# A change to a kernel

A Trainium2 kernel in raw Bass. Each change is traced through the code before it is run; then its result is given, and at the end why.

## The inputs

From the reference program:

~~~python
D_MODEL = 1024
BATCH = 1
SEQ = 512
DEPTH = 2
ATTN_HEAD_DIM = 64
ATTN_HEADS = D_MODEL // 128
ATTN_KV_HEADS = ATTN_HEADS // 4
ROPE_DIM = ATTN_HEAD_DIM // 4
ROPE_THETA = 500000.0
WINDOW = 128
ATTN_BLOCK = 128
MLSTM_HEAD_DIM = 128
MLSTM_HEADS = D_MODEL // 256
MLSTM_CHUNK = 64
CONV_WIDTH = 4
N_EXPERTS = 16
N_GROUPS = 4
EXPERTS_PER_GROUP = N_EXPERTS // N_GROUPS
TOP_K = 2
D_FF_EXPERT = D_MODEL // 2
MOE_BLOCK = 256
EPS = 1e-6
ATTN_Q_W = ATTN_HEADS * ATTN_HEAD_DIM
ATTN_KV_W = ATTN_KV_HEADS * ATTN_HEAD_DIM
MLSTM_W = MLSTM_HEADS * MLSTM_HEAD_DIM
IN_WIDTHS = (ATTN_Q_W, ATTN_KV_W, ATTN_KV_W, 2 * MLSTM_W, MLSTM_W, MLSTM_HEADS, MLSTM_HEADS, MLSTM_W, D_MODEL, D_MODEL)
D_IN = ATTN_Q_W + 2 * ATTN_KV_W + 4 * MLSTM_W + 2 * MLSTM_HEADS + 2 * D_MODEL
kernel_name = "hybrid_swa_mlstm_grouped_moe_trunk"
~~~

The reference program's inputs, by name, type and shape:

~~~text
x: float32 [1, 512, 1024]
c: float32 [1, 1024]
positions: int32 [1, 512]
ada_w: float32 [2, 1024, 6144]
ada_b: float32 [2, 6144]
norm_mix_w: float32 [2, 1024]
norm_ffn_w: float32 [2, 1024]
w_in: float32 [2, 1024, 4872]
b_igate: float32 [2, 4]
b_fgate: float32 [2, 4]
q_norm_w: float32 [2, 64]
k_norm_w: float32 [2, 64]
sinks: float32 [2, 8]
conv_w: float32 [2, 4, 1024]
conv_b: float32 [2, 1024]
mlstm_norm_w: float32 [2, 512]
w_attn_up: float32 [2, 512, 1024]
w_mlstm_up: float32 [2, 512, 1024]
w_out: float32 [2, 1024, 1024]
router_w: float32 [1024, 16]
router_bias: float32 [16]
w_gate: float32 [2, 16, 1024, 512]
w_up: float32 [2, 16, 1024, 512]
w_down: float32 [2, 16, 512, 1024]
~~~

## The kernel

This version passes the check below. Parts that the changes do not touch are left out, as marked.

~~~python
from contextlib import ExitStack
import numpy as np
import concourse.bass as bass
from concourse import mybir
ALU = mybir.AluOpType
ACT = mybir.ActivationFunctionType
F32 = mybir.dt.float32
BF16 = mybir.dt.bfloat16
I32 = mybir.dt.int32
U32 = mybir.dt.uint32
AX = mybir.AxisListType
P = 128
# ... lines 13 to 15 left out
MB = 64
RING = 6
BUF = 3
# ... lines 19 to 22 left out
def group_order(NT, NH, HM):
# ... lines 24 to 42 left out
    for j in range(8):
        if j >= 2:
            o += [("gb", j)]
# ... lines 46 to 53 stand in the diff
          router_w, router_bias, w_gate, w_up, w_down, out):
    _, S, D = x.shape
    DEPTH = ada_w.shape[0]
    NT = S // P
    KD = D // P
# ... lines 59 to 63 left out
    HM = b_igate.shape[1]
    DM = 128
    E = router_w.shape[1]
    NG = 4
    EG = E // NG
    F = w_gate.shape[3]
# ... lines 70 to 81 stand in the diff
            return ctx.enter_context(nc.sbuf_tensor(name, shape, dt))
        ring = sb("weight_ring", [P, RING, 4096])
        xs = sb("x_tokens", [P, NT, D])
        regA = sb("regA", [P, NT * D])
        hT = sb("h_features", [P, KD, S])
        regB = sb("regB", [P, 6 * S])
        regP = sb("regP", [P, 2 * 2 * 512])
        regU = sb("regU", [P, 2 * 516])
        vaug = sb("mlstm_v_and_one", [P, NT, HM, DM + 1])
        merged = sb("merged_features", [P, KD, S])
        xn = regA[:, :].rearrange("p (i d) -> p i d", i=NT)
# ... lines 93 to 109 left out
        rt = regP[:, 0:1024]
# ... lines 111 to 117 left out
        mflat = merged[:, :, :].rearrange("p a b -> p (a b)")
        small = mflat[:, 0:D]
        squares = hT[:, 0:2, :].rearrange("p a b -> p (a b)")
        head_squares = mflat[:, 1024:2048]
        xg = [mflat[0:MB, 0:D], mflat[MB:2 * MB, 0:D]]
        xT = mflat[:, 1024:1024 + KD * MB].rearrange("p (k r) -> p k r", k=KD)
        hsil = mflat[:, 1536:2048]
# ... lines 125 to 131 stand in the diff
        as8 = lambda ap: ap.rearrange("p (k n) -> p k n", k=KD)
        gate_w = [as8(ring[:, 1, :]), as8(ring[:, 3, :]), hT[:, :, :]]
        up_w = [as8(ring[:, 0, :]), as8(ring[:, 4, :]), as8(regA[:, :])]
        down_w = [[ring[:, 2, D * k:D * k + D] for k in range(FC)],
                  [regB[:, D * k:D * k + D] for k in range(FC - 1)] + [vflat[:, 0:D]],
# ... lines 137 to 142 stand in the diff
            return buf[:, 512 * (n % 2):512 * (n % 2) + 512]
        ident = sb("ident", [P, P])
# ... lines 145 to 149 left out
        fold = sb("fold16", [P, E])
        cz = sb("c_padded", [P, KD, 32])
        rwz = sb("router_padded", [P, KD, 32])
        cosr = sb("cos", [P, NT, HALF])
        sinr = sb("sin", [P, NT, HALF])
# ... lines 155 to 163 stand in the diff
        A2 = sb("scale2", [P, KD])
        wmc = sb("mlstm_norm_half", [P, HM])
        g1bc = sb("g1_rows", [P, D])
# ... lines 167 to 173 left out
        rs = sb("rstd", [P, 16])
# ... lines 175 to 178 left out
        colR = sb("gate_cols", [P, NT, 4, HM])
# ... lines 180 to 185 stand in the diff
        ps = [ctx.enter_context(nc.psum_tensor(f"bank{b}", [P, 512], F32)) for b in range(8)]
        pj = ps[0:2]
        att_s = [ps[2], ps[3]]
        att_t = [ps[4], ps[5]]
        mix_sems, moe_sems = [], []
        def lsem(name):
            s = ctx.enter_context(nc.semaphore(name))
            mix_sems.append(s)
            return s
        def esem(name):
            s = ctx.enter_context(nc.semaphore(name))
            moe_sems.append(s)
            return s
        def gsem(name):
            return ctx.enter_context(nc.semaphore(name))
# ... lines 201 to 209 stand in the diff
        head_sq, head_ask, head_pow, head_xn, head_step = (gsem(n) for n in (
            "head_sq", "head_ask", "head_pow", "head_xn", "head_step"))
        yg_in = [[gsem(f"yg_in{k}_{i}") for i in range(NT)] for k in range(2)]
        w_dn = [gsem(f"w_down{p}") for p in range(BUF)]
        HELD = [len(range(p, E, BUF)) for p in range(BUF)]
        item_in = {n: lsem(f"{n}_in") for n in ("q", "kv", "mqk0", "mqk1", "mv", "mo", "ga0", "ga1", "ya", "yb",
                                                "gb0", "gb1", "wo0", "wo1")}
# ... lines 217 to 223 stand in the diff
        pj_free = [lsem("pj_free0"), lsem("pj_free1")]
        dve_step, pow_ask, pow_done = (lsem(n) for n in ("dve_step", "pow_ask", "pow_done"))
        xn_ready, qk_ready, qk_sq = lsem("xn_ready"), lsem("qk_ready"), lsem("qk_sq")
        s_ready, s_read, m_ready, e_ready, p_norm, pt_ready, pt_evac, o_ready, o_evac = (lsem(n) for n in (
            "s_ready", "s_read", "m_ready", "e_ready", "p_norm", "pt_ready", "pt_evac", "o_ready", "o_evac"))
        rows_ready = lsem("rows_ready")
        gates_f, stack_zero = lsem("gates_f"), lsem("stack_zero")
        ma_ready, ma_act, w_ready, mb_ready, ic_ready, c_upd, hm_ready = (lsem(n) for n in (
# ... lines 232 to 237 stand in the diff
                              "ht_ready", "ht_evac", "y_ready", "y_taken"))
        w_gu = [esem(f"w_gate_up{p}") for p in range(BUF)]
        DN = (16, 32, 16)
        out_done, passed = gsem("out_done"), gsem("passed")
# ... lines 242 to 259 left out
        def of(w, l, e):
            return w.rearrange("l e (k p) f -> (l e) p k f", p=P)[bass.ds(l * E + e, 1)].rearrange("a p k f -> p (a k) f")
        def of_pairs(w, l, e):
            return w.rearrange("l e (m p r) f -> (l e) p m (r f)", p=P, r=2)[bass.ds(l * E + e, 1)].rearrange("a p m n -> p (a m) n")
        def paired(cols, k):
            c0 = 2 * P * (k // 2)
            return cols[:, c0:c0 + 2 * P].rearrange("t (p r) -> t r p", r=2)[:, k % 2, :]
        def blocks_through(eng, e):
            return eng.value_load(tabs[0:1, bass.ds(e + 32, 1)], min_val=1, max_val=MAXB)
        def through(eng, name, i):
            eng.wait_ge(pj_ready, GI[(name, i)] + 1)
        def arrived(eng, name):
            eng.wait_ge(item_in[name], 16)
        def ready(eng, name, i=0):
            g = GI[(name, i)]
            eng.wait_ge(pj_ready, g + 1)
            return pj[g % 2], pj_free[g % 2]
        def h1_bank(i, half):
            return ps[4 + 2 * (i % 2) + half]
        def wait_reg(eng, sem, value):
            eng.wait_ge(sem, value)
            eng.sem_inc(passed, 1)
# ... lines 282 to 322 left out
        block = ctx.enter_context(nc.Block())
        @block.sync
        def _(sp):
# ... lines 326 to 329 left out
            def load(l, name):
                dst, src = item(l, name)
# ... lines 332 to 337 stand in the diff
                load(0, name)
            sp.wait_ge(zeroed, 1)
            param_spreads(sp, 0)
# ... lines 341 to 347 stand in the diff
                    ahead, c_ = STREAM[n]
# ... lines 349 to 351 left out
                sp.dma_start(g2bc[0:64, :], lay(ada_b, l)[:, 5 * D:5 * D + 512].to_broadcast([64, 512])).then_inc(g2_in, 16)
                sp.dma_start(g2bc[64:P, :], lay(ada_b, l)[:, 5 * D + 512:6 * D].to_broadcast([64, 512])).then_inc(g2_in, 16)
                sp.dma_start(xsave.rearrange("(i p) d -> p i d", p=P), xs[:, :, :]).then_inc(x_kept, 16)
                sp.wait_ge(head_sum, HEAD_ADA)
                for name in ("mqk0", "mqk1", "mv", "mo"):
# ... lines 357 to 366 stand in the diff
                for done in moe_sems:
                    sp.sem_clear(done)
                sp.sem_inc(moe_cleared, 1)
# ... lines 370 to 383 left out
                through(sp, "ga", 7)
                load(l, "gb1")
                def load_gate(p, e):
# ... lines 387 to 396 stand in the diff
                summed(sp, 3)
                load_ada(5)
                through(sp, "hmT", NT - 1)
                load(l, "wo0")
                for n in range(6, len(STREAM) - 1):
# ... lines 402 to 405 left out
                    if n == 9:
                        through(sp, "gb", 3)
                        load_gate(1, 1)
                summed(sp, 9)
# ... lines 410 to 425 stand in the diff
                for done in mix_sems:
                    sp.sem_clear(done)
                sp.sem_inc(mix_cleared, 1)
# ... lines 429 to 445 left out
        def _(pool):
            po = nc.gpsimd
            n_const = [0]
            def pc_link(ins):
                n_const[0] += 1
                ins.then_inc(pool_const, 1)
                pool.wait_ge(pool_const, n_const[0])
# ... lines 453 to 460 stand in the diff
            po.memset(mask[:, :], 0.0)
            po.memset(maskT[:, :], 0.0)
            pc_link(po.memset(nhalf[:, :], -0.5))
            po.affine_select(out=ident[:, :], in_=ident[:, :], compare_op=ALU.not_equal, fill=1.0, base=0,
                             pattern=[[-1, P]], channel_multiplier=1)
            po.affine_select(out=mask[:, 0:P], in_=mask[:, 0:P], compare_op=ALU.is_gt, fill=NEG, base=0,
                             pattern=[[1, P]], channel_multiplier=-1)
            po.affine_select(out=mask[:, P:256], in_=mask[:, P:256], compare_op=ALU.is_ge, fill=NEG, base=0,
                             pattern=[[-1, P]], channel_multiplier=1)
            po.affine_select(out=maskT[:, :], in_=maskT[:, :], compare_op=ALU.is_ge, fill=NEG, base=0,
                             pattern=[[1, P]], channel_multiplier=-1)
            po.affine_select(out=triu[:, :], in_=onesb[:, :], compare_op=ALU.is_gt, fill=0.0, base=0,
                             pattern=[[1, P]], channel_multiplier=-1)
            for k in range(1, 8):
# ... lines 475 to 481 stand in the diff
                po.tensor_tensor(dst, src, nhalf[:, 0:w], ALU.pow).then_inc(pow_done, 1)
            def head_power(t):
                for i in range(NT):
                    wait_head(pool, head_sq, t, NT, i + 1)
                    po.tensor_scalar(ss[:, i:i + 1], ss[:, i:i + 1], 1.0 / D, EPS, ALU.mult, ALU.add).then_inc(head_ask, 1)
                    wait_head(pool, head_ask, t, NT, i + 1)
                    po.tensor_tensor(rs[:, i:i + 1], ss[:, i:i + 1], nhalf[:, 0:1], ALU.pow).then_inc(head_pow, 1)
            head_power(0)
            pool.sem_inc(moe_done, 1)
            with pool.Fori(0, DEPTH) as l:
                start_layer(pool, l)
                pool.wait_ge(h1_ready, 2 * NT)
                po.memset(rstack[:, :], 0.0).then_inc(stack_zero, 1)
# ... lines 495 to 497 left out
                    power(5 + i, fin[:, 8:12], fin[:, 4:8])
# ... lines 499 to 539 stand in the diff
                pool.sem_inc(moe_done, 1)
        @block.scalar
        def _(act):
            ac = nc.scalar
            act.dma_start(xs[:, :, :], x.rearrange("a (i p) d -> p (a i) d", p=P)).then_inc(x_in, 16)
            act.wait_ge(c_cols, 1)
            ac.activation(cz[:, :, 0], ps[2][:, 0:KD], ACT.Silu).then_inc(act_const, 1)
            def square(t, i):
                ac.activation(head_squares, xs[:, i, :], ACT.Square, accum_out=ss[:, i:i + 1]).then_inc(head_sq, 1)
# ... lines 549 to 579 left out
            with act.Fori(0, DEPTH) as l:
# ... lines 581 to 647 left out
                for s in range(16):
                    if s < 8:
                        conv_act(s)
                        if s == 0:
# ... lines 652 to 659 stand in the diff
                        i = s - 12
                        bank, free = ready(act, "mo", i)
                        ac.activation(mo_t[:, i, :], bank[:, :], ACT.Tanh, scale=0.5).then_inc(free, 1)
# ... lines 663 to 708 left out
                for j in range(8):
                    bank, free = ready(act, "gb", j)
                    if j >= 2:
# ... lines 712 to 730 stand in the diff
                nb1 = ac.value_load(tabs[0:1, 48:49], min_val=E - 1, max_val=MAXB - 1)
                def xt_act():
                    for k in range(0, KD, 2):
# ... lines 734 to 741 stand in the diff
                    ac.activation(hxT[:, :, :].rearrange("p k r -> p (k r)"), ps[4][:, 0:FC * MB], ACT.Copy).then_inc(ht_evac, 1)
# ... lines 743 to 760 stand in the diff
                    act.wait_ge(gu_ready, b + 2)
# ... lines 762 to 777 stand in the diff
# ... lines 778 to 788 left out
        def _(pe):
# ... lines 790 to 828 left out
            with pe.Fori(0, DEPTH) as l:
                start_layer(pe, l)
                def take(name, i=0):
                    g = GI[(name, i)]
                    if g >= 2:
                        pe.wait_ge(pj_free[g % 2], g // 2)
                    return pj[g % 2]
# ... lines 836 to 1001 left out
                for i in range(NT):
# ... lines 1003 to 1006 left out
                    ins.then_inc(pj_ready, 1)
                for j in range(8):
                    if j >= 2:
                        feature_group("gb", j, hT, 8, 512)
                    if j == 0:
                        for g in (GI[("hmT", NT - 1)], GI[("hmT", NT - 2)]):
                            pe.wait_ge(pj_free[g % 2], g // 2 + 1)
# ... lines 1014 to 1019 stand in the diff
                            arrived(pe, "wo0")
# ... lines 1021 to 1052 stand in the diff
                    for j in range(i):
                        te.matmul(bank[:, E * i:E * i + E], onesb[:, :], Mb[:, j, :], start=(j == 0), stop=False)
                    te.matmul(bank[:, E * i:E * i + E], triu[:, :], Mb[:, i, :], start=(i == 0), stop=True)
# ... lines 1056 to 1061 stand in the diff
                nb1 = te.value_load(tabs[0:1, 48:49], min_val=E - 1, max_val=MAXB - 1)
                def x_transposes(p):
# ... lines 1064 to 1066 left out
                    ins.then_inc(xt_ready, 1)
# ... lines 1068 to 1084 left out
                def in_buffer(e, products, sems, each, held):
                    def there(p):
                        wait_reg(pe, sems[p], l * (held[p] * each[p]) + (e // BUF) * each[p] + each[p])
# ... lines 1088 to 1090 left out
                    with pe.Else():
                        with pe.If(e % BUF == 1):
                            there(1)
                        with pe.Else():
                            there(2)
                pe.wait_ge(xg_in[0], 16)
                x_transposes(0)
                pe.wait_ge(xt_evac_a, 1)
                pe.wait_ge(xt_evac_d, 1)
                pe.wait_ge(w_gu[0], 32)
                gate_up(0)
                pe.wait_ge(xg_in[1], 16)
                x_transposes(1)
                h_transposes(0)
                with pe.Fori(0, nb1) as b:
                    e1 = te.value_load(tabs[0:1, bass.ds(b + 1, 1)], min_val=0, max_val=E - 1)
                    e0 = te.value_load(tabs[0:1, bass.ds(b, 1)], min_val=0, max_val=E - 1)
                    pe.wait_ge(xt_evac_a, b + 2)
                    pe.wait_ge(xt_evac_d, b + 2)
                    in_buffer(e1, gate_up, w_gu, (32, 32, 32), (0, 0, 0))
                    with pe.If(b % 2 == 0):
                        wait_reg(pe, xg_in[0], (b // 2) * 16 + 32)
                        x_transposes(0)
                    with pe.Else():
                        wait_reg(pe, xg_in[1], (b // 2) * 16 + 32)
                        x_transposes(1)
                    pe.wait_ge(ht_evac, b + 1)
                    pe.wait_ge(y_taken, b + 1)
                    in_buffer(e0, down, w_dn, DN, HELD)
                    h_transposes(b + 1)
                pe.wait_ge(ht_evac, nb)
                pe.wait_ge(y_taken, nb)
                last = (E - 1) % BUF
                wait_reg(pe, w_dn[last], (l + 1) * (HELD[last] * DN[last]))
# ... lines 1125 to 1129 left out
        def _(dve):
# ... lines 1131 to 1203 left out
            with dve.Fori(0, DEPTH) as l:
                n = [0]
                asks = [0]
                def link(ins):
                    n[0] += 1
                    ins.then_inc(dve_step, 1)
                    dve.wait_ge(dve_step, n[0])
# ... lines 1211 to 1358 left out
                for s in range(16):
# ... lines 1360 to 1367 left out
                        att_pt(s - 5)
# ... lines 1369 to 1375 stand in the diff
                    link(ve.tensor_tensor(argm[:, h, :].rearrange("p (i t) -> p i t", t=P), bank[:, :].rearrange("p (i t) -> p i t", t=P),
                                          maskT[:, :].unsqueeze(1).to_broadcast([P, NT, P]), ALU.add))
# ... lines 1378 to 1442 left out
                for j in range(8):
                    bank, free = ready(dve, "yb", j)
                    g = GI[("gb", j)]
                    dve.wait_ge(pj_free[g % 2], g // 2 + 1)
# ... lines 1447 to 1449 left out
                    if N_HALVED + 1 + j < len(STREAM):
# ... lines 1451 to 1476 stand in the diff
                link(ve.reciprocal(s_, s_))
# ... lines 1478 to 1537 left out
                ve.sem_inc(routed, 1)
                link(ve.tensor_reduce(lo, by_token(ms), AX.X, ALU.add))
# ... lines 1540 to 1553 stand in the diff
                    link(ve.tensor_reduce(wsel[:, k, :], by_token(big), AX.X, ALU.add))
# ... lines 1555 to 1558 left out
                nb = ve.value_load(tabs[0:1, 47:48], min_val=E, max_val=MAXB)
# ... lines 1560 to 1628 left out
~~~

## The check

Each version is built for the chip and then run in the instruction-level simulator with its race detector on. The run must end, and the outputs must be finite and agree with the reference within bounds. A version can fail by a data race, a semaphore race, a deadlock, NaN or inf, wrong values, a read of memory that it has not written, or a refusal by the build. The simulator fills memory that was never written with NaN and refuses most reads of bytes that still belong to an earlier tile. The race detector takes semaphore waits and drains, with what follows from them, as order. Queue order serves between TensorE's matmuls and transposes, except in the row-tile case below; on another engine it does not order a compute instruction's write after an earlier compute instruction's read, whatever the distance. It also counts as data races, when nothing orders them, two engines on one PSUM bank and 32-partition quadrant, reads included; two matmuls from different row tiles of one tiling mode into one bank and quadrant; and two Pool instructions in which different Q7 cores both read or both write the same 16 partitions, the cores being counted from each operand's start partition. A wait on an engine's compute instruction covers its earlier compute instructions. Most reads of SBUF or PSUM bytes last written under another tensor's name are refused, padding included.

## Change 1, to the kernel above

~~~diff
--- before.py
+++ after.py
@@ -46,8 +46,7 @@
         o += [("yb", j)]
     for i in range(NT):
         o += [("wo", 2 * i), ("wo", 2 * i + 1)]
-    o += [("h2T", k) for k in range(8)]
-    o += [("rl", 0), ("lg", 0), ("rank", 0)]
+    o += [("rank", 0)]
     return {name: n for n, name in enumerate(o)}
 def trunk(nc, x, c, positions, ada_w, ada_b, norm_mix_w, norm_ffn_w, w_in, b_igate, b_fgate,
           q_norm_w, k_norm_w, sinks, conv_w, conv_b, mlstm_norm_w, w_attn_up, w_mlstm_up, w_out,
@@ -70,12 +69,12 @@
     FC = F // P
     assert (S, D, HD, HQ, HM, E, F) == (512, 1024, 64, 8, 4, 16, 512)
     MAXB = (2 * S + E * (MB - 1)) // MB
-    ROWS = ((MAXB + 3) * MB + P - 1) // P * P
     AQ, AK, MQK, MV, MI, MF, MO, GA, GB = 0, 512, 768, 1792, 2304, 2308, 2312, 2824, 3848
     assert GB + D == w_in.shape[2]
     GI = group_order(NT, HM, HM)
     KSCALE = DM ** -0.5 / 4.0
-    xd = nc.dram_tensor("expert_rows", [ROWS, D], F32).ap()
+    yd = nc.dram_tensor("expert_results", [MAXB * MB, D], F32).ap()
+    xlin = nc.dram_tensor("token_rows", [S, D], F32).ap()
     xsave = nc.dram_tensor("x_kept", [S, D], F32).ap()
     with ExitStack() as ctx:
         def sb(name, shape, dt=F32):
@@ -125,7 +124,6 @@
         hx = mflat[0:MB, 2048:2560]
         hxT = mflat[:, 2560:2560 + FC * MB].rearrange("p (k r) -> p k r", k=FC)
         yb = mflat[:, 3072:3584]
-        zeros = vaug[:, :, :, :].rearrange("p a b c -> p (a b c)")[:, 0:D]
         rows4 = mflat[0:HM, D:D + 6 * S].rearrange("p (r t) -> p r t", r=6)
         yg = [hT[:, :, :].rearrange("p a b -> p (a b)").rearrange("p (i d) -> p i d", i=NT), xn]
         vflat = vaug[:, :, :, :].rearrange("p a b c -> p (a b c)")
@@ -137,6 +135,13 @@
                   [ring[:, 5, D * k:D * k + D] for k in range(FC)]]
         head_w = [as8(ring[:, 0, :]), as8(ring[:, 1, :]), as8(ring[:, 2, :]), hT[:, :, :]]
         ada_home = {"x": as8(xs[:, :, :].rearrange("p i d -> p (i d)")), "A": as8(regA[:, :]), 1: as8(ring[:, 1, :])}
+        xtile = regP[:, 1024:2048].rearrange("p (k t) -> p k t", k=KD)
+        rl_rows = regU[:, 0:P]
+        rwa = regU[:, P:P + KD * 32].rearrange("p (k e) -> p k e", k=KD)
+        idx = regU[0:MB, P:P + 32].bitcast(I32)
+        idx_at = regU[0:MB, P + 32:P + 34].bitcast(I32)
+        logit = regU[:, 448:512]
+        lbias = regU[:, P + KD * 32:P + KD * 32 + E]
         mrow = regU[:, 0:1024].rearrange("p (b n) -> p b n", b=2)
         def sum_buf(n):
             buf = regU if n < N_HALVED else regP
@@ -155,9 +160,10 @@
         rbias = sb("router_bias", [P, E])
         thr = sb("block_thresholds", [P, 7])
         iog = sb("iota_minus", [P, 4])
-        ioe = sb("block_iota", [1, 32])
+        io64 = sb("iota64", [P, 64])
+        pcol = sb("partition_number", [P, 1])
         nhalf = sb("minus_half", [P, 16])
-        pc = sb("param_cols", [P, P])
+        pc = sb("param_cols", [P, 96])
         modc = sb("mod_cols", [P, 48])
         modn = sb("next_mod_cols", [P, 16])
         A1 = sb("scale1", [P, KD])
@@ -180,6 +186,8 @@
         decb = sb("decay", [P, HM, 4])
         fin = sb("fin_small", [P, 32])
         Mb = sb("assigned_bf16", [P, NT, E], BF16)
+        in_block = regU[:, 512:768].bitcast(BF16).rearrange("p (j r) -> p j r", j=2 * NT)
+        of_block = regU[:, 768:1024].bitcast(BF16).rearrange("p (j b) -> p j b", j=2 * NT)
         slot_u = sb("slot_index", [P, 2, NT], U32)
         wsel = sb("gate_weights", [P, 2, NT])
         tabs = sb("block_tables", [1, 64], I32)
@@ -201,9 +209,9 @@
         c_in, pos_in, angles = gsem("c_in"), gsem("pos_in"), gsem("angles")
         const_in, pool_const, dve_const, act_const = (gsem(n) for n in (
             "const_in", "pool_const", "dve_const", "act_const"))
-        zeroed, rows_zeroed, c_cols, x_in = (gsem(n) for n in ("zeroed", "rows_zeroed", "c_cols", "x_in"))
+        zeroed, c_cols, x_in = (gsem(n) for n in ("zeroed", "c_cols", "x_in"))
         mix_done, mix_cleared, moe_done, moe_cleared = (gsem(n) for n in ("mix_done", "mix_cleared", "moe_done", "moe_cleared"))
-        params_in, spreads_in, scattered = gsem("params_in"), gsem("spreads_in"), gsem("scattered")
+        params_in, spreads_in, rows_out = gsem("params_in"), gsem("spreads_in"), gsem("rows_out")
         head_in = [gsem(f"head_in{n}") for n in range(HEAD_ADA)]
         head_sum, head_row, head_bc, head_read, param_cols, mod_ready = (gsem(n) for n in (
             "head_sum", "head_row", "head_bc", "head_read", "param_cols", "mod_ready"))
@@ -217,7 +225,7 @@
         x_kept = gsem("x_kept_out")
         ada_in = {at: lsem(f"ada_in_{at}") for at in ada_home}
         ada_summed, ada_total, ada_read = lsem("ada_summed"), lsem("ada_total"), lsem("ada_read")
-        xg_in, y_out = [esem("xg_in0"), esem("xg_in1")], esem("y_out")
+        xg_in, y_out, idx_step = [esem("xg_in0"), esem("xg_in1")], esem("y_out"), esem("idx_step")
         g2_in, x_back = gsem("g2_in"), gsem("x_back")
         h1_ready, h1_low, h1_high = (lsem(n) for n in ("h1_ready", "h1_low", "h1_high"))
         pj_ready = lsem("pj_ready")
@@ -232,6 +240,10 @@
             "ma_ready", "ma_act", "w_ready", "mb_ready", "ic_ready", "c_upd", "hm_ready"))
         tb_sum, merged_ready, x_upd, ffn_sq = (lsem(n) for n in ("tb_sum", "merged_ready", "x_upd", "ffn_sq"))
         conv_in, conv_z, conv_t = lsem("conv_in"), lsem("conv_z"), lsem("conv_t")
+        xt_there, xt_low, xt_high, rl_there, rl_taken, lg_there, lb_there, rw_folded = (lsem(n) for n in (
+            "xt_there", "xt_low", "xt_high", "rl_there", "rl_taken", "lg_there", "lb_there", "rw_folded"))
+        lg_taken = lsem("lg_taken")
+        z_there, inverse, idx_sum, idx_there = (lsem(n) for n in ("z_there", "inverse", "idx_sum", "idx_there"))
         routed, tables, combined = lsem("routed"), lsem("tables"), esem("combined")
         xt_ready, xt_evac_a, xt_evac_d, gu_ready, sil_ready, hx_ready, ht_ready, ht_evac, y_ready, y_taken = (
             esem(n) for n in ("xt_ready", "xt_evac_a", "xt_evac_d", "gu_ready", "sil_ready", "hx_ready",
@@ -332,6 +344,7 @@
                 sp.dma_start(dst, src).then_inc(item_in[name], 16)
             for j in range(HEAD_ADA):
                 load_head(j)
+            sp.sem_inc(mix_cleared, 1)
             with nc.allow_non_contiguous_dma(reason="positions by token"):
                 sp.dma_start(rt[:, 0:NT].bitcast(I32), positions.rearrange("a (i p) -> p (a i)", p=P)).then_inc(pos_in, 16)
             for name in ("q", "kv"):
@@ -341,7 +354,6 @@
             for r in range(2):
                 sp.dma_start(rwz[:, r:KD:2, 0:E], router_w.rearrange("(m p r) e -> p m r e", p=P, r=2)[:, :, r, :]).then_inc(const_in, 16)
             sp.dma_start(rbias[:, :], router_bias.rearrange("(a e) -> a e", a=1).to_broadcast([P, E])).then_inc(const_in, 16)
-            sp.sem_inc(mix_cleared, 1)
             with sp.Fori(0, DEPTH) as l:
                 nxt = nc.s_assert_within(l + 1, 1, DEPTH - 1, skip_runtime_bounds_check_because="used where l < DEPTH - 1 only")
                 def load_ada(n):
@@ -357,10 +369,6 @@
                     load(l, name)
                 wait_reg(sp, x_kept, l * 16 + 16)
                 load_ada(0)
-                with sp.If(l == 0):
-                    sp.wait_ge(zeroed, 2)
-                    sp.dma_start(xd.rearrange("(n p) d -> p n d", p=P),
-                                 zeros.unsqueeze(1).to_broadcast([P, ROWS // P, D])).then_inc(rows_zeroed, 16)
                 through(sp, "q", NT - 1)
                 load(l, "ga0")
                 wait_reg(sp, moe_done, l * 4 + 4)
@@ -387,10 +395,18 @@
                     sp.dma_start(gate_w[p].rearrange("p (m r) n -> p m (r n)", r=2), of_pairs(w_gate, l, e)).then_inc(w_gu[p], 16)
                 def load_up(p, e):
                     sp.dma_start(up_w[p].rearrange("p (m r) n -> p m (r n)", r=2), of_pairs(w_up, l, e)).then_inc(w_gu[p], 16)
+                def load_down(p, e):
+                    if p != 1:
+                        sp.dma_start(ring[:, (2, 1, 5)[p], :].rearrange("p (k n) -> p k n", k=FC), of(w_down, l, e)).then_inc(w_dn[p], 16)
+                    else:
+                        sp.dma_start(regB[:, :].rearrange("p (k n) -> p k n", n=D), of(w_down, l, e)[:, 0:FC - 1, :]).then_inc(w_dn[p], 16)
+                        sp.dma_start(down_w[p][FC - 1].unsqueeze(1), of(w_down, l, e)[:, FC - 1:FC, :]).then_inc(w_dn[p], 16)
                 def load_expert(p, e):
                     wait_reg(sp, gu_ready, blocks_through(sp, e - BUF))
                     load_gate(p, e)
                     load_up(p, e)
+                    wait_reg(sp, y_ready, blocks_through(sp, e - BUF))
+                    load_down(p, e)
                 through(sp, "ya", 7)
                 load_ada(4)
                 load_ada(11)
@@ -410,16 +426,20 @@
                 sp.dma_start(xs[:, :, :], xsave.rearrange("(i p) d -> p i d", p=P)).then_inc(x_back, 16)
                 through(sp, "gb", 7)
                 load_up(0, 0)
+                through(sp, "yb", 7)
+                load_down(0, 0)
+                load_down(1, 1)
                 summed(sp, len(STREAM) - 1)
                 load_gate(0, 0)
                 through(sp, "wo", 2 * NT - 1)
                 load_up(1, 1)
-                sp.wait_ge(pj_ready, GI[("rl", 0)] + 1)
+                load_down(2, 2)
+                sp.wait_ge(ffn_sq, NT)
                 load_gate(2, 2)
-                sp.wait_ge(xt_ready, 1)
+                wait_reg(sp, rows_out, l * (16 * NT) + 16 * NT)
                 load_up(2, 2)
                 with sp.If(l < DEPTH - 1):
-                    sp.wait_ge(x_upd, NT)
+                    sp.wait_ge(rl_there, NT)
                     param_rows(sp, nxt)
                     param_spreads(sp, nxt)
                 wait_reg(sp, mix_done, l * 4 + 4)
@@ -453,8 +473,7 @@
             po.memset(rwz[:, :, :], 0.0)
             po.memset(wgz[:, :, :], 0.0).then_inc(zeroed, 1)
             pool.wait_ge(zeroed, 1)
-            po.memset(cz[:, :, :], 0.0)
-            po.memset(zeros, 0.0).then_inc(zeroed, 1)
+            po.memset(cz[:, :, :], 0.0).then_inc(zeroed, 1)
             po.memset(ones[:, :], 1.0)
             po.memset(onesb[:, :], 1.0)
             po.memset(ident[:, :], 0.0)
@@ -475,7 +494,8 @@
                 po.memset(thr[:, k - 1:k], float(MB * k))
             for g in range(4):
                 po.memset(iog[:, g:g + 1], float(g - 8))
-            pc_link(po.iota(ioe[:, :], pattern=[[1, 32]], base=0, channel_multiplier=0, allow_small_or_imprecise_dtypes=True))
+            po.iota(pcol[:, :], pattern=[[0, 1]], base=0, channel_multiplier=1, allow_small_or_imprecise_dtypes=True)
+            pc_link(po.iota(io64[:, :], pattern=[[1, 64]], base=0, channel_multiplier=0, allow_small_or_imprecise_dtypes=True))
             def power(n, dst, src):
                 pool.wait_ge(pow_ask, n)
                 w = src.shape[1]
@@ -499,41 +519,34 @@
                 for j in range(KD):
                     pool.wait_ge(tb_sum, j + 1)
                     po.tensor_tensor(merged[:, j, :], merged[:, j, :], tb[:, j % 2, :], ALU.add).then_inc(merged_ready, 1)
-                def load_down(p, e):
-                    if p != 1:
-                        po.dma_start(ring[:, (2, 1, 5)[p], :].rearrange("p (k n) -> p k n", k=FC), of(w_down, l, e)).then_inc(w_dn[p], 16)
-                    else:
-                        po.dma_start(regB[:, :].rearrange("p (k n) -> p k n", n=D), of(w_down, l, e)[:, 0:FC - 1, :]).then_inc(w_dn[p], 16)
-                        po.dma_start(down_w[p][FC - 1].unsqueeze(1), of(w_down, l, e)[:, FC - 1:FC, :]).then_inc(w_dn[p], 16)
-                through(pool, "yb", 7)
-                load_down(0, 0)
-                load_down(1, 1)
                 for i in range(NT):
                     power(9 + i, rs[:, 4 + i:5 + i], ss[:, 4 + i:5 + i])
-                through(pool, "wo", 2 * NT - 1)
-                load_down(2, 2)
-                pool.wait_ge(xn_ready, NT)
-                pool.wait_ge(rows_zeroed, 16)
-                for k in (1, 0):
-                    pool.wait_ge(routed, 3 - k)
-                    for i in range(NT):
-                        po.indirect_dma_start(out=xd, out_offset=bass.IndirectOffsetOnAxis(ap=slot_u[:, k, i:i + 1], axis=0),
-                                              in_=xn[:, i, :], in_offset=None).then_inc(scattered, 16)
+                def gather_rows(p, index):
+                    po.indirect_dma_start(out=xg[p], out_offset=None, in_=xlin,
+                                          in_offset=bass.IndirectOffsetOnAxis(ap=index, axis=0)).then_inc(xg_in[p], 16)
+                pool.wait_ge(idx_there, 1)
+                wait_reg(pool, moe_cleared, l + 1)
+                wait_reg(pool, rows_out, l * (16 * NT) + 16 * NT)
+                gather_rows(0, idx[:, 0:1])
+                gather_rows(1, idx[:, 1:2])
                 pool.wait_ge(tables, 1)
                 nb = po.value_load(tabs[0:1, 47:48], min_val=E, max_val=MAXB)
+                nb1 = po.value_load(tabs[0:1, 48:49], min_val=E - 1, max_val=MAXB - 1)
                 start_experts(pool, l)
-                def next_down(p, e):
-                    wait_reg(pool, y_ready, blocks_through(po, e - BUF))
-                    load_down(p, e)
-                with pool.Fori(1, E // BUF) as i:
-                    for p in range(BUF):
-                        next_down(p, i * BUF + p)
-                for e in range(E // BUF * BUF, E):
-                    next_down(e % BUF, e)
+                with pool.Fori(0, nb1) as b:
+                    wait_reg(pool, xt_ready, b + 1)
+                    with pool.If(b % 2 == 0):
+                        po.tensor_copy(idx_at[:, 0:1], idx[:, bass.ds(b + 2, 1)]).then_inc(idx_step, 1)
+                        wait_reg(pool, idx_step, b + 1)
+                        gather_rows(0, idx_at[:, 0:1])
+                    with pool.Else():
+                        po.tensor_copy(idx_at[:, 1:2], idx[:, bass.ds(b + 2, 1)]).then_inc(idx_step, 1)
+                        wait_reg(pool, idx_step, b + 1)
+                        gather_rows(1, idx_at[:, 1:2])
                 for k in range(2):
                     wait_reg(pool, y_out, (nb if k else blocks_through(po, E - 2)) * 32 + 32)
                     for i in range(NT):
-                        po.indirect_dma_start(out=yg[k][:, i, :], out_offset=None, in_=xd,
+                        po.indirect_dma_start(out=yg[k][:, i, :], out_offset=None, in_=yd,
                                               in_offset=bass.IndirectOffsetOnAxis(ap=slot_u[:, k, i:i + 1], axis=0)).then_inc(yg_in[k][i], 16)
                 with pool.If(l < DEPTH - 1):
                     head_power(l + 1)
@@ -652,8 +665,6 @@
                             gates_act()
                     elif s < 12:
                         i = s - 8
-                        if i == 0:
-                            act.wait_ge(rows_zeroed, 16)
                         bank, free = ready(act, "mv", i)
                         ac.activation(vaug[:, i, :, 0:DM], bank[:, :].rearrange("p (h n) -> p h n", h=HM), ACT.Copy).then_inc(free, 1)
                     else:
@@ -712,19 +723,18 @@
                         act.wait_ge(merged_ready, j - 1)
                     ac.activation(tb[:, j % 2, :], bank[:, :], ACT.Tanh, scale=0.5).then_inc(free, 1)
                 for i in range(NT):
-                    act.wait_ge(x_upd, i + 1)
+                    act.wait_ge(x_upd, 2 * i + 2)
                     if i:
                         act.wait_ge(ffn_sq, i)
                     ac.activation(squares, xs[:, i, :], ACT.Square, accum_out=ss[:, 4 + i:5 + i]).then_inc(ffn_sq, 1)
-                for k in range(1, KD, 2):
-                    bank, free = ready(act, "h2T", k)
-                    ac.activation(hT[:, k, :], bank[:, :], ACT.Identity, scale=A2[:, k:k + 1],
-                                  bias=modc[:, 24 + k:25 + k]).then_inc(free, 1)
-                bank, free = ready(act, "rl")
-                act.wait_ge(ffn_sq, NT)
-                ac.activation(small[:, 0:512], bank[:, :], ACT.Copy).then_inc(free, 1)
-                bank, free = ready(act, "lg")
-                ac.activation(rt[:, 0:64], bank[:, 0:64], ACT.Exp, scale=-1.0).then_inc(free, 1)
+                    act.wait_ge(xt_there, 2 * i + 1)
+                    ac.activation(xtile[:, 0:4, :].rearrange("p k t -> p (k t)"), ps[4][:, :], ACT.Copy).then_inc(xt_low, 1)
+                    act.wait_ge(rl_there, i + 1)
+                    ac.activation(rl_rows, ps[6][:, 0:P], ACT.Copy).then_inc(rl_taken, 1)
+                    act.wait_ge(xn_ready, i + 1)
+                    act.dma_start(xlin[P * i:P * i + P, :], xn[:, i, :]).then_inc(rows_out, 16)
+                act.wait_ge(z_there, 1)
+                ac.activation(rt[:, 0:64], logit, ACT.Exp, scale=-1.0).then_inc(z_there, 1)
                 act.wait_ge(tables, 1)
                 nb = ac.value_load(tabs[0:1, 47:48], min_val=E, max_val=MAXB)
                 start_experts(act, l)
@@ -734,8 +744,6 @@
                         last = ac.activation(xT[:, k, :], ps[2][:, MB * k:MB * k + MB], ACT.Identity,
                                              scale=A2[:, k:k + 1], bias=modc[:, 24 + k:25 + k])
                     last.then_inc(xt_evac_a, 1)
-                def load_rows(p, b):
-                    act.dma_start(xg[p], xd[bass.ds(b * MB, MB), :]).then_inc(xg_in[p], 16)
                 def silu_():
                     ac.activation(hsil[64:P, :], ps[3][0:64, :], ACT.Silu).then_inc(sil_ready, 1)
                 def h_evac():
@@ -743,18 +751,13 @@
                 def store_rows(b):
                     wait_reg(act, y_taken, b + 2)
                     for h in range(2):
-                        act.dma_start(xd[bass.ds(b * MB, MB), 512 * h:512 * h + 512], yb[64 * h:64 * h + 64, :]).then_inc(y_out, 16)
-                wait_reg(act, scattered, l * (32 * NT) + 32 * NT)
-                load_rows(0, 0)
-                load_rows(1, 1)
+                        act.dma_start(yd[bass.ds(b * MB, MB), 512 * h:512 * h + 512], yb[64 * h:64 * h + 64, :]).then_inc(y_out, 16)
                 act.wait_ge(xt_ready, 1)
                 xt_act()
-                load_rows(0, 2)
                 act.wait_ge(gu_ready, 1)
                 silu_()
                 act.wait_ge(xt_ready, 2)
                 xt_act()
-                load_rows(1, 3)
                 act.wait_ge(ht_ready, 1)
                 h_evac()
                 with act.Fori(0, nb1) as b:
@@ -762,16 +765,10 @@
                     silu_()
                     act.wait_ge(xt_ready, b + 3)
                     xt_act()
-                    with act.If(b % 2 == 0):
-                        load_rows(0, b + 4)
-                    with act.Else():
-                        load_rows(1, b + 4)
                     act.wait_ge(ht_ready, b + 2)
                     h_evac()
                     store_rows(b)
                 store_rows(nb1)
-                wait_reg(act, xg_in[0], ((nb + 4) // 2) * 16)
-                wait_reg(act, xg_in[1], ((nb + 3) // 2) * 16)
                 with act.If(l < DEPTH - 1):
                     start_layer(act, l + 1)
                     wait_reg(act, mod_ready, l + 2)
@@ -1014,6 +1011,29 @@
                     feature_group("yb", j, hmT, 4, D)
                     mod_sum(N_HALVED + j)
                 pe.wait_ge(merged_ready, 8)
+                def x_tile(i):
+                    if i:
+                        pe.wait_ge(xt_low, i)
+                        pe.wait_ge(xt_high, i)
+                    for k in range(KD):
+                        if k % 4 == 0:
+                            pe.wait_ge(x_upd, 2 * i + k // 4 + 1)
+                        ins = te.transpose(ps[4 + k // 4][:, P * (k % 4):P * (k % 4) + P], paired(xs[:, i, :], k), ident[:, :])
+                        if k % 4 == 3:
+                            ins.then_inc(xt_there, 1)
+                def logits(i):
+                    pe.wait_ge(xt_low, i + 1)
+                    pe.wait_ge(xt_high, i + 1)
+                    if i:
+                        pe.wait_ge(rl_taken, i)
+                    for k in range(KD):
+                        g = k % 4
+                        ins = te.matmul(ps[6][32 * g:32 * g + 32, 0:P], rwa[:, k, :], xtile[:, k, :], start=(k < 4), stop=(k >= 4))
+                    ins.then_inc(rl_there, 1)
+                def by_token(i):
+                    pe.wait_ge(rl_taken, i + 1)
+                    pe.wait_ge(lg_taken, i + 1)
+                    te.matmul(ps[7][:, E * i:E * i + E], rl_rows, fold[:, :], start=True, stop=True).then_inc(lg_there, 1)
                 for i in range(NT):
                     for h in range(2):
                         if h == 0 and i == 0:
@@ -1021,32 +1041,24 @@
                             arrived(pe, "wo1")
                         if i == 1 and h == 0:
                             mod_sum(len(STREAM) - 1)
+                            pe.wait_ge(rw_folded, 1)
+                            for k in range(KD):
+                                ins = te.matmul(ps[7][:, E * NT:E * NT + E], modc[:, 24 + k:25 + k].to_broadcast([P, P]), rwz[:, k, 0:E],
+                                                start=(k == 0), stop=(k == KD - 1))
+                            ins.then_inc(lb_there, 1)
+                        if i and h == 1:
+                            x_tile(i - 1)
                         bank = take("wo", 2 * i + h)
                         for k in range(KD):
                             ins = te.matmul(bank[:, :], merged[:, k, P * i:P * i + P],
                                             slot(f"wo{k // 4}", 4, D)[:, k % 4, 512 * h:512 * h + 512], start=(k == 0), stop=(k == KD - 1))
                         ins.then_inc(pj_ready, 1)
-                pe.wait_ge(xn_ready, NT)
-                for k in range(KD):
-                    bank = take("h2T", k)
-                    for i in range(NT):
-                        ins = te.transpose(bank[:, P * i:P * i + P], xn[:, i, P * k:P * k + P], ident[:, :])
-                    ins.then_inc(pj_ready, 1)
-                g = GI[("h2T", KD - 1)]
-                pe.wait_ge(pj_free[g % 2], g // 2 + 1)
-                pe.wait_ge(pj_free[1 - g % 2], (g - 1) // 2 + 1)
-                bank = take("rl")
-                pe.wait_ge(const_in, 16 * 3)
-                for k in range(KD):
-                    g = k % 4
-                    ins = te.matmul(bank[32 * g:32 * g + 32, :], rwz[:, k, :], hT[:, k, :], start=(k < 4), stop=(k >= 4))
-                ins.then_inc(pj_ready, 1)
-                g = GI[("rl", 0)]
-                pe.wait_ge(pj_free[g % 2], g // 2 + 1)
-                bank = take("lg")
-                for i in range(NT):
-                    ins = te.matmul(bank[:, E * i:E * i + E], small[:, P * i:P * i + P], fold[:, :], start=True, stop=True)
-                ins.then_inc(pj_ready, 1)
+                    if i:
+                        logits(i - 1)
+                        by_token(i - 1)
+                x_tile(NT - 1)
+                logits(NT - 1)
+                by_token(NT - 1)
                 pe.wait_ge(routed, 1)
                 bank = take("rank")
                 for i in range(NT):
@@ -1056,6 +1068,10 @@
                 for j in range(NT):
                     ins = te.matmul(bank[:, E * NT:E * NT + E], onesb[:, :], Mb[:, j, :], start=(j == 0), stop=(j == NT - 1))
                 ins.then_inc(pj_ready, 1)
+                pe.wait_ge(inverse, 1)
+                for j in range(2 * NT):
+                    ins = te.matmul(ps[7][0:MB, P:P + 64], in_block[:, j, :], of_block[:, j, :], start=(j == 0), stop=(j == 2 * NT - 1))
+                ins.then_inc(idx_sum, 1)
                 pe.wait_ge(tables, 1)
                 nb = te.value_load(tabs[0:1, 47:48], min_val=E, max_val=MAXB)
                 start_experts(pe, l)
@@ -1369,7 +1385,6 @@
                     if s == 12:
                         gate_rows()
                     if s == 7:
-                        dve.wait_ge(rows_zeroed, 16)
                         ve.memset(vaug[:, :, :, DM:DM + 1], 1.0)
                 for h in range(HM):
                     bank, free = ready(dve, "mubc", h)
@@ -1451,26 +1466,44 @@
                         sum_ada(N_HALVED + 1 + j)
                     mod_chunk(N_HALVED + j)
                 wait_reg(dve, x_back, l * 16 + 16)
+                dve.wait_ge(merged_ready, 8)
+                dve.wait_ge(const_in, 16 * 3)
+                link(ve.tensor_tensor(rwa, rwz[:, :, :], A2[:, :].unsqueeze(2).to_broadcast([P, KD, 32]), ALU.mult))
+                ve.sem_inc(rw_folded, 1)
+                def x_high(i):
+                    dve.wait_ge(xt_there, 2 * i + 2)
+                    ve.tensor_copy(xtile[:, 4:KD, :].rearrange("p k t -> p (k t)"), ps[5][:, :]).then_inc(xt_high, 1)
+                def logit_rows(i):
+                    dve.wait_ge(lg_there, i + 1)
+                    link(ve.scalar_tensor_tensor(logit[:, E * i:E * i + E], ps[7][:, E * i:E * i + E], rs[:, 4 + i:5 + i], lbias, ALU.mult, ALU.add))
+                    ve.sem_inc(lg_taken, 1)
                 for i in range(NT):
                     for h in range(2):
                         bank, free = ready(dve, "wo", 2 * i + h)
                         link(ve.scalar_tensor_tensor(regP[:, 0:512], bank[:, :], 0.5, g1bc[:, 512 * h:512 * h + 512], ALU.mult, ALU.mult))
                         ve.sem_inc(free, 1)
-                        link(ve.tensor_tensor(xs[:, i, 512 * h:512 * h + 512], xs[:, i, 512 * h:512 * h + 512], regP[:, 0:512], ALU.add))
-                    ve.sem_inc(x_upd, 1)
+                        ve.tensor_tensor(xs[:, i, 512 * h:512 * h + 512], xs[:, i, 512 * h:512 * h + 512], regP[:, 0:512], ALU.add).then_inc(x_upd, 1)
+                        dve.wait_ge(x_upd, 2 * i + h + 1)
+                        if i and h == 0:
+                            x_high(i - 1)
+                        if i == 1 and h == 0:
+                            dve.wait_ge(lb_there, 1)
+                            link(ve.tensor_copy(lbias, ps[7][:, E * NT:E * NT + E]))
+                            ve.sem_inc(lg_taken, 1)
                     if i == 0:
                         mod_chunk(len(STREAM) - 1)
+                    if i == NT - 1:
+                        x_high(i)
                     dve.wait_ge(ffn_sq, i + 1)
                     link(ve.tensor_scalar(ss[:, 4 + i:5 + i], ss[:, 4 + i:5 + i], 1.0 / D, EPS, ALU.mult, ALU.add))
                     ask_power()
                     ve.tensor_scalar(xn[:, i, :].rearrange("t (m r p) -> t m r p", r=2, p=P), xs[:, i, :].rearrange("t (m p r) -> t m r p", p=P, r=2),
                                      rs[:, 4 + i:5 + i], None, ALU.mult).then_inc(xn_ready, 1)
-                for k in range(0, KD, 2):
-                    bank, free = ready(dve, "h2T", k)
-                    ve.tensor_scalar(hT[:, k, :], bank[:, :], A2[:, k:k + 1], modc[:, 24 + k:25 + k], ALU.mult, ALU.add).then_inc(free, 1)
-                g = GI[("lg", 0)]
-                dve.wait_ge(pj_free[g % 2], g // 2 + 1)
-                dve.wait_ge(const_in, 16 * 3)
+                    if i:
+                        logit_rows(i - 1)
+                logit_rows(NT - 1)
+                ve.sem_inc(z_there, 1)
+                dve.wait_ge(z_there, 2)
                 r = lambda a, w: rt[:, a:a + w]
                 s_, sel = r(0, 64), r(64, 64)
                 link(ve.tensor_scalar(s_, s_, 1.0, None, ALU.add))
@@ -1540,14 +1573,32 @@
                 link(ve.tensor_tensor(lo, lo, hi, ALU.subtract))
                 link(ve.tensor_scalar(slot_u[:, 0, :], lo, 1.0, None, ALU.subtract))
                 ve.sem_inc(routed, 1)
+                block, row = r(780, 2 * NT), r(788, 2 * NT)
+                link(ve.tensor_scalar(block, r(772, 2 * NT), 1.0 / MB, 0.5 / MB - 0.5 - 1.0 / MB, ALU.mult, ALU.add))
+                link(ve.tensor_scalar(block, block, BIG, None, ALU.add))
+                link(ve.tensor_scalar(block, block, -BIG, None, ALU.add))
+                link(ve.scalar_tensor_tensor(row, block, -float(MB), r(772, 2 * NT), ALU.mult, ALU.add))
+                ve.scalar_tensor_tensor(in_block, io64[:, :].unsqueeze(1).to_broadcast([P, 2 * NT, 64]), 1.0,
+                                        row.unsqueeze(2).to_broadcast([P, 2 * NT, 64]), ALU.add, ALU.is_equal)
+                at_block, at_tile = of_block[:, :, 0:32], of_block[:, :, 32:64]
+                link(ve.tensor_tensor(at_block, io64[:, 0:32].unsqueeze(1).to_broadcast([P, 2 * NT, 32]),
+                                      block.unsqueeze(2).to_broadcast([P, 2 * NT, 32]), ALU.is_equal))
+                link(ve.tensor_tensor(at_tile.rearrange("p (k i) b -> p k i b", k=2), at_block.rearrange("p (k i) b -> p k i b", k=2),
+                                      io64[:, 0:NT].unsqueeze(1).unsqueeze(3).to_broadcast([P, 2, NT, 32]), ALU.mult))
+                link(ve.tensor_scalar(at_block, at_block, pcol[:, 0:1], None, ALU.mult))
+                ve.sem_inc(inverse, 1)
                 tb32, first = regP[0:1, 1152:1664], regP[0:1, 1664:1696]
                 link(ve.tensor_tensor(tb32.rearrange("p (b e) -> p b e", e=E), cum[0:1, :].unsqueeze(1).to_broadcast([1, 32, E]),
-                                      ioe[:, :].unsqueeze(2).to_broadcast([1, 32, E]), ALU.is_le))
+                                      io64[0:1, 0:32].unsqueeze(2).to_broadcast([1, 32, E]), ALU.is_le))
                 link(ve.tensor_reduce(first, tb32.rearrange("p (b e) -> p b e", e=E), AX.X, ALU.add))
                 ve.tensor_copy(tabs[0:1, 0:32], first)
                 ve.tensor_copy(tabs[0:1, 32:48], cum[0:1, :])
                 link(ve.tensor_scalar(tabs[0:1, 48:49], cum[0:1, E - 1:E], 1.0, None, ALU.subtract))
                 ve.sem_inc(tables, 1)
+                dve.wait_ge(idx_sum, 1)
+                link(ve.tensor_copy(r(800, 32)[0:MB], ps[7][0:MB, P:P + 32]))
+                link(ve.scalar_tensor_tensor(idx[:, :], ps[7][0:MB, P + 32:P + 64], float(P), r(800, 32)[0:MB], ALU.mult, ALU.add))
+                ve.sem_inc(idx_there, 1)
                 for k, at in enumerate((lo, hi)):
                     link(ve.tensor_tensor(by_token(big), by_token(ms), at.unsqueeze(2).to_broadcast([P, NT, E]), ALU.is_equal))
                     link(ve.tensor_tensor(big, big, s_, ALU.mult))
~~~

### Trace

1. The diff in order.
- Groups `h2T`, `rl`, `lg` leave `group_order`; only `rank` follows `wo`.
- `xd` is replaced by `yd` and `xlin`; `zeros` goes.
- New views: `xtile` = regP 1024:2048. In regU: `rl_rows` 0:128, `rwa` 128:384, `lbias` 384:400, `logit` 448:512, `idx` 128:160 and `idx_at` 160:162 on 64 partitions, `in_block` 512:768, `of_block` 768:1024.
- `ioe` becomes `io64`, `pcol` is added, `pc` shrinks from 128 to 96 columns.
- Semaphores: `rows_zeroed` and `scattered` go; `rows_out`, `idx_step`, the `xt_*`, `rl_*`, `lg_*`, `lb_there`, `rw_folded`, `z_there`, `inverse`, `idx_*` names arrive.
- SP takes over `load_down`; its `mix_cleared` increment moves up and its late waits change.
- Pool drops the scatter and gathers token rows per block.
- ACT copies ps[4] and ps[6], stores `xlin`, and drops `load_rows`.
- PE adds `x_tile`, `logits`, `by_token`, the bias product on ps[7] and the inverse product.
- DVE adds the folded router weights, logits and the slot inversion.

2. Do PE, ACT and DVE lock up in the `wo` loop? PE at i=1 issues wo2, `x_tile(0)` (x_upd 1, then 2), wo3, `logits(0)` (xt_low 1, xt_high 1), then `by_token(0)` (rl_taken 1, lg_taken 1). DVE at i=0 waits ffn_sq 1, which ACT gives after x_upd 2. DVE at i=1, h=0 reads wo2, waits xt_there 2, then lb_there 1, which PE issued before wo2. lg_taken becomes 1, and `logit_rows(0)` later waits lg_there 1. Each is supplied without a cycle.

3. Middle and last trips. At i=2 PE's `x_tile(1)` needs xt_low 1 and xt_high 1, both met; `by_token(1)` needs lg_taken 2, from `logit_rows(0)`. At i=3 DVE reaches `x_high(3)` and waits xt_there 8. PE first does `by_token(2)`, needing lg_taken 3 from DVE's i=2 `logit_rows(1)`, then `x_tile(3)`, needing x_upd 8, already given. ACT's fourth Square needs xn_ready 3, given at i=2. The final `by_token(3)` uses lg_taken 4, while the last `logit_rows` raises 5.

4. Is `xtile` overwritten while PE reads it? ACT's copy i follows its wait on rl_there i. DVE's `x_high(i)` waits xt_there 2i+2, a PE instruction issued after `logits(i-1)`, so the wait covers it. `rl_rows` is rewritten only after rl_there i+1, which follows `by_token(i-1)` in PE order. The row buffer closes likewise.

5. PSUM. ps[4] and ps[5] pass through xt_there and xt_low/xt_high. ps[6] is rewritten after rl_taken. On ps[7], `by_token(i)` waits for DVE's previous read through lg_taken, and the inverse product waits `inverse`, after every logit read. The four matmul quadrants in `logits` are column tiles with K=128, not different row tiles; `start=(k < 4)` clears each quadrant once, as the Trainium skill's PSUM page gives the zero region per bank and quadrant. The bank of `mod_sum(len(STREAM) - 1)` is in left-out lines.

6. Are A2 and modc 24:32 final when `rwa` is made before the last `mod_chunk`? `load_ada(11)` and `range(6, len(STREAM) - 1)` suggest twelve chunks; which one is last is in left-out lines. Nothing printed makes it a part of shift2 or scale2. `const_in` 48 covers both router loads and the bias, and PE receives that order through rw_folded.

7. Feature order. `paired` gives feature 256*(k//2)+2p+(k%2); `rwz` is loaded by `(m p r)` identically. rstd times x·(A2·W) plus shift2·W equals the old logits, without the old hT. ACT's Exp waits z_there 1 and DVE waits 2; the increments are in a chain, so neither wait can be met by the wrong one.

8. Inversion numbers. `slot_u` is lo minus 1, so r(772, 8) holds slot+1 if lo and hi are contiguous there. block before rounding is slot/64 + 1/128 - 1/2: slot 0 gives -0.492, slot 63 gives 0.492, slot 64 gives 0.508. Rounding gives 0, 0, 1. BIG's value is in left-out lines. row is 1..64 and `io64 + 1` matches it. `at_tile` is formed before `at_block` is scaled by pcol. Values up to 127 are exact in BF16, and idx = 128*tile + p matches `xlin[P * i:P * i + P]`. Padding rows of a block give index 0, a legal row whose result nobody gathers.

9. Scratch. regU 512:1024 holds 512 BF16 columns per view, 8*64. idx lies over `rwa`, whose last PE reader precedes idx_sum. r(780..831) is new inside rt; the placement of cum is in left-out lines. `tb32` lies in xtile after PE's last logits.

10. Gathers. Pool waits idx_there, moe_cleared l+1 and rows_out 64l+64, with four stores of 16 each per layer. Blocks 0 and 1 go first, then b+2 in `Fori(0, nb1)`, last block nb. MAXB = (1024+1008)//64 = 31, so column 31 is within 32. At trip b, xt_ready b+1 shows that block b was transposed, freeing xg[b%2]. PE had waited for that gather, so `idx_at`'s earlier reader has finished too. PE waits for all nb+1 gathers, so a later clear of xg_in is ordered. idx_step b+1 orders copy before gather.

11. Removed waits. `rows_zeroed` protected vaug only from the zero source DMA, now gone. SP's load into hT waits ffn_sq 4, the last `squares` write; the load into regA waits rows_out, the last DMA read of xn. `load_down` keeps the yb 7 and wo 7 conditions. In `load_expert`, waiting y_ready for expert e-3 needs gate and up weights up to e-2 and down weights up to e-3, which SP has already issued, so no cycle arises.

12. yd is never zeroed, but each slot gathered lies in a stored block, and y_out still gates it. Layer l+1's stores to xlin follow PE's waits on all gathers. cz's memset now carries zeroed 2, ahead of which rwz and wgz are done. The tensors' sizes in SBUF change by +256+4-128-128 bytes, 4 net; unprinted uses of `pc` must fit 96.

13. Weighing: no printed line produces a fault. The riskiest new access is Pool's rewrite of `idx_at` and `xg[p]` under a dynamic loop, closed by `wait_reg(pool, xt_ready, b + 1)`. Residual risk sits in the unseen rt layout, BIG and the stream order. The forecast is a pass.

Verdict before the run: it passes the check (chance of passing: 71 in 100).

### Result

The version failed with a semaphore race.

~~~text
SemaphoreRace: Pool (I-4810) drains, which waits for semaphore $165 xg_in1 to reach 368, the software DGE's count for the DMAs it queued on it, but the semaphore is at 192 after being decremented or cleared without a dma_reset: on hardware Pool is still waiting (dma_reset the semaphore before clearing it).
~~~

## Trying a fix

The message says Pool drains on `xg_in1`: its queued DMAs make 368, that is 23 gathers, while the semaphore stands at 192, 12 gathers, after a clear. The change moved the row loads from ACT to `po.indirect_dma_start` in `gather_rows`, but left `xg_in` built by `esem`, so `for done in moe_sems` clears it each layer. The software DGE's count keeps the first layer's gathers: 23 - 12 = 11 gathers likely belong to layer 0. `xg_in0` has the same slip. `yg_in`, also counted by Pool gathers, is a `gsem` and is never cleared. A plain `gsem` pair would need a base, and the gathers per layer vary with `nb`. One uncleared pair for each layer keeps every wait value. Separate parity tests keep each `Else` from following nested tests.

~~~diff
--- before.py
+++ after.py
@@ -226,5 +226,6 @@
         ada_in = {at: lsem(f"ada_in_{at}") for at in ada_home}
         ada_summed, ada_total, ada_read = lsem("ada_summed"), lsem("ada_total"), lsem("ada_read")
-        xg_in, y_out, idx_step = [esem("xg_in0"), esem("xg_in1")], esem("y_out"), esem("idx_step")
+        xg_in = [[gsem(f"xg_in{d}_{p}") for p in range(2)] for d in range(DEPTH)]
+        y_out, idx_step = esem("y_out"), esem("idx_step")
         g2_in, x_back = gsem("g2_in"), gsem("x_back")
         h1_ready, h1_low, h1_high = (lsem(n) for n in ("h1_ready", "h1_low", "h1_high"))
@@ -523,6 +524,8 @@
                     power(9 + i, rs[:, 4 + i:5 + i], ss[:, 4 + i:5 + i])
                 def gather_rows(p, index):
-                    po.indirect_dma_start(out=xg[p], out_offset=None, in_=xlin,
-                                          in_offset=bass.IndirectOffsetOnAxis(ap=index, axis=0)).then_inc(xg_in[p], 16)
+                    for d in range(DEPTH):
+                        with pool.If(l == d):
+                            po.indirect_dma_start(out=xg[p], out_offset=None, in_=xlin,
+                                                  in_offset=bass.IndirectOffsetOnAxis(ap=index, axis=0)).then_inc(xg_in[d][p], 16)
                 pool.wait_ge(idx_there, 1)
                 wait_reg(pool, moe_cleared, l + 1)
@@ -540,5 +543,5 @@
                         wait_reg(pool, idx_step, b + 1)
                         gather_rows(0, idx_at[:, 0:1])
-                    with pool.Else():
+                    with pool.If(b % 2 == 1):
                         po.tensor_copy(idx_at[:, 1:2], idx[:, bass.ds(b + 2, 1)]).then_inc(idx_step, 1)
                         wait_reg(pool, idx_step, b + 1)
@@ -1110,5 +1113,9 @@
                         with pe.Else():
                             there(2)
-                pe.wait_ge(xg_in[0], 16)
+                def gathered(p, count):
+                    for d in range(DEPTH):
+                        with pe.If(l == d):
+                            wait_reg(pe, xg_in[d][p], count)
+                gathered(0, 16)
                 x_transposes(0)
                 pe.wait_ge(xt_evac_a, 1)
@@ -1116,5 +1123,5 @@
                 pe.wait_ge(w_gu[0], 32)
                 gate_up(0)
-                pe.wait_ge(xg_in[1], 16)
+                gathered(1, 16)
                 x_transposes(1)
                 h_transposes(0)
@@ -1126,8 +1133,8 @@
                     in_buffer(e1, gate_up, w_gu, (32, 32, 32), (0, 0, 0))
                     with pe.If(b % 2 == 0):
-                        wait_reg(pe, xg_in[0], (b // 2) * 16 + 32)
+                        gathered(0, (b // 2) * 16 + 32)
                         x_transposes(0)
-                    with pe.Else():
-                        wait_reg(pe, xg_in[1], (b // 2) * 16 + 32)
+                    with pe.If(b % 2 == 1):
+                        gathered(1, (b // 2) * 16 + 32)
                         x_transposes(1)
                     pe.wait_ge(ht_evac, b + 1)
~~~

Each layer's gathers now count on their own pair, which no printed line clears, so the software DGE's count and the semaphore agree at the drain. PE's waits keep their values because each pair starts at zero. The patch adds two semaphores net, and nested tests on `l` inside the block loops. The old fault showed with all of the second layer's gathers likely queued, so little can still hide behind it. A pass is likely. Chance of passing: 80 in 100.

The patched version passed the check.

The run confirms that one pair of semaphores for each layer closes the race; the patched version was not run on a chip. The patch cures the fault: gathers and wait counts stay as they were, and no wait is added. It spends two more semaphores, and two more again for each further layer. The split parity tests were not tested alone. That 11 gathers belong to layer 0 remains a guess.

## Why change 1 failed

The rule comes from the message: the software DGE keeps a running count for each semaphore on which Pool queues DMAs, and a clear without a dma_reset leaves that count ahead of the value. Before the change, `act.dma_start(xg[p], ...)` raised these semaphores through the hardware DGE, so that rule did not touch SP's clear. That a chip would hang rests on the message.

The trace in hindsight. Step 10 stopped short: "PE waits for all nb+1 gathers, so a later clear of xg_in is ordered." That order was taken as sufficient; who now queues the DMAs on the cleared semaphore was not asked. Step 1 even recorded that Pool gathers and ACT drops `load_rows`, without following the semaphore's kind.

The printed code pointed at it. In the version before the change, `scattered`, `yg_in` and `w_dn`, all raised by DMAs that Pool queued, are `gsem`, and `w_dn` has cumulative waits through `HELD`. `w_gu`, loaded by SP, is `esem` with held counts of 0.

Step 13 concluded that no printed line produces a fault and placed the residual risk in the unseen rt layout, BIG and the stream order. That was false: the `esem` line, `gather_rows` and SP's clear loop are all printed.

To carry over. When Pool queues a DMA, as when one moves there from SP or ACT, check whether its completion semaphore is decremented or cleared anywhere without a dma_reset: by this checker's message, that leaves the software DGE's count ahead of the semaphore, however well the clear is ordered.
